# A change to a kernel

A Trainium2 kernel in Tile. Each change is traced through the code before it is run; then its result is given, and at the end why.

## The inputs

From the reference program:

~~~python
D_MODEL = 1024
BATCH = 1
SEQ = 1024
DEPTH = 1
RET_HEADS = 8
RET_DK = 64
RET_DV = 128
RET_CHUNK = 128
ROPE_BASE = 10000.0
SB_HEADS = 8
SB_DH = 64
SB_BLOCK = 128
PEER_HEADS = 8
N_KEYS = 128
N_EXPERTS = N_KEYS * N_KEYS
PEER_TOPK = 16
PEER_DKEY = 256
PEER_CHUNK = 128
EPS = 1e-6
RET_QK = RET_HEADS * RET_DK
RET_V = RET_HEADS * RET_DV
SB_W = SB_HEADS * SB_DH
IN_SIZES = (RET_QK, RET_QK, RET_V, RET_V, SB_W, SB_W, SB_W, D_MODEL, D_MODEL)
IN_WIDTH = sum(IN_SIZES)
kernel_name = 'hybrid_retention_stickbreak_peer'
_drawn_inputs = setup_inputs
def setup_inputs(seed: int = 0) -> dict:
    key = jax.random.key(seed)
    ks = jax.random.split(key, 17)
    f = jnp.float32
    nrm = lambda k, shape, s: jax.random.normal(k, shape, f) * s
    gain = lambda k, shape: 1.0 + 0.02 * jax.random.normal(k, shape, f)
    return {
        'x': jax.random.normal(ks[0], (BATCH, SEQ, D_MODEL), f),
        'norm_attn': gain(ks[1], (DEPTH, D_MODEL)),
        'w_in': nrm(ks[2], (DEPTH, D_MODEL, IN_WIDTH), D_MODEL ** -0.5),
        'ret_q_norm': gain(ks[3], (DEPTH, RET_DK)),
        'ret_k_norm': gain(ks[4], (DEPTH, RET_DK)),
        'ret_group_norm': gain(ks[5], (DEPTH, RET_V)),
        'sb_q_norm': gain(ks[6], (DEPTH, SB_DH)),
        'sb_k_norm': gain(ks[7], (DEPTH, SB_DH)),
        'w_branch_ret': nrm(ks[8], (DEPTH, RET_V, D_MODEL), RET_V ** -0.5),
        'w_branch_sb': nrm(ks[9], (DEPTH, SB_W, D_MODEL), SB_W ** -0.5),
        'w_out': nrm(ks[10], (DEPTH, D_MODEL, D_MODEL), D_MODEL ** -0.5),
        'norm_ffn': gain(ks[11], (DEPTH, D_MODEL)),
        'peer_w_q': nrm(ks[12], (DEPTH, D_MODEL, PEER_HEADS * PEER_DKEY), D_MODEL ** -0.5),
        'peer_sub_keys_1': nrm(ks[13], (DEPTH, N_KEYS, PEER_DKEY // 2), (PEER_DKEY // 2) ** -0.5),
        'peer_sub_keys_2': nrm(ks[14], (DEPTH, N_KEYS, PEER_DKEY // 2), (PEER_DKEY // 2) ** -0.5),
        'peer_u': nrm(ks[15], (DEPTH, N_EXPERTS, D_MODEL), D_MODEL ** -0.5),
        'peer_v': nrm(ks[16], (DEPTH, N_EXPERTS, D_MODEL), PEER_HEADS ** -0.5),
    }
def setup_inputs(seed=0):
    import zlib
    import numpy as np
    out = dict(_drawn_inputs(seed))
    spreads = {}
    factors = {'ret_q_norm': 3.516,
     'ret_k_norm': 11.625,
     'ret_group_norm': 10.359,
     'sb_q_norm': 22.538,
     'sb_k_norm': 25.818,
     'norm_ffn': 9.863}
    for name, (base, spread) in spreads.items():
        noise = np.random.default_rng([zlib.crc32(name.encode()), seed]).standard_normal(out[name].shape)
        drawn = base * np.exp(spread * noise) if base else spread * noise
        out[name] = __import__('jax').numpy.asarray(drawn.astype(out[name].dtype))
    for name, factor in factors.items():
        out[name] = (out[name] * factor).astype(out[name].dtype)
    return out
~~~

## The kernel

This version passes the check below.

~~~python
import math
from contextlib import ExitStack
import concourse.bass as bass
import concourse.tile as tile
from concourse import mybir
from concourse._compat import with_exitstack
F32 = mybir.dt.float32
F32R = mybir.dt.float32r
BF16 = mybir.dt.bfloat16
I32 = mybir.dt.int32
U32 = mybir.dt.uint32
AF = mybir.ActivationFunctionType
OP = mybir.AluOpType
AX = mybir.AxisListType
PSUM = bass.MemoryType.PSUM
DRAM = bass.MemoryType.DRAM
D = 1024
S = 1024
P = 128
KT = D // P
NB = S // P
H = 8
NKEY = 128
TOPK = 16
EPS = 1e-6
NCAND = [TOPK // (a + 1) for a in range(TOPK)]
OFFC = [sum(NCAND[:a]) for a in range(TOPK)]
NC_ALL = sum(NCAND)
PAIRS = [(a, a + 1, NCAND[a]) for a in range(8)] + [(8, 16, 1)]
C_RQ, C_RK, C_RV, C_RG, C_SQ, C_SK, C_SV, C_GA, C_GB = 0, 512, 1024, 2048, 3072, 3584, 4096, 4608, 5632
GROUPS = [(0, 3), (3, 6), (6, 8)]
FETCH = [0, 6, 7]
DENSE = [b for b in range(NB) if b not in FETCH]
def hpos(h):
    u = (h % 2) * 4 + h // 2
    return slice(u * P, (u + 1) * P)
TAIL = 28.0
GATES = 38.4
BEHIND = 40000
START, PACE = 100.0, 3.1
@with_exitstack
def layer(ctx: ExitStack, tc: tile.TileContext, a: dict, out: bass.AP, dbg=None, stop=None):
    nc = tc.nc
    V, A, G, T, DQ = nc.vector, nc.scalar, nc.gpsimd, nc.tensor, nc.sync
    dram = ctx.enter_context(tc.tile_pool(name="dram", bufs=1, space=DRAM))
    const = ctx.enter_context(tc.tile_pool(name="const", bufs=1))
    gat = ctx.enter_context(tc.tile_pool(name="gat", bufs=1))
    small = ctx.enter_context(tc.tile_pool(name="small", bufs=2))
    tl = ctx.enter_context(tc.tile_pool(name="tl", bufs=1))
    def load_const(pool, name, shape, dt=F32):
        t = pool.tile(shape, dt, name="c_" + name)
        DQ.dma_start(t, a[name])
        return t
    def row_bcast(pool, name, n):
        t = pool.tile([P, n], F32, name="b_" + name)
        DQ.dma_start(t, bass.AP(tensor=a[name].tensor, offset=a[name].offset, ap=[[0, P], [1, n]]))
        return t
    ident = load_const(const, "ident", [P, P])
    iota = load_const(const, "iota", [P, P])
    def per_block(name, shape):
        return [dram.tile(shape, F32, name=f"{name}{b}") for b in range(NB)]
    d_sq, d_sk, d_sv = (per_block(n, [P, 512]) for n in ("d_sq", "d_sk", "d_sv"))
    d_rq, d_rk = (per_block(n, [P, 512]) for n in ("d_rq", "d_rk"))
    d_rv, d_yn, d_x1, d_hn = (per_block(n, [P, D]) for n in ("d_rv", "d_yn", "d_x1", "d_hn"))
    d_sel = per_block("d_sel", [P, 3, P])
    ND = len(DENSE) * P
    d_hT = [[dram.tile([P, ND], F32, name=f"d_hT{u}_{k}") for k in range(KT)] for u in range(2)]
    d_G = dram.tile([P, P, ND], F32, name="d_G")
    ready = []
    g_idx = {b: gat.tile([P, P], I32, name=f"g_idx{b}") for b in FETCH}
    g_gate = {b: gat.tile([P, P], F32, name=f"g_gate{b}") for b in FETCH}
    SETS = {AF.Exp: "natural_log_exp_and_others", AF.Ln: "natural_log_exp_and_others",
            AF.Silu: "silu_and_others", AF.Sigmoid: "sigmoid_and_others",
            AF.Gelu_apprx_tanh: "gelu_apprx_tanh_and_others"}
    table = {"set": None, "load": None, "since": []}
    order = mybir.DependencyInfo(mybir.DependencyClass.NoSync, mybir.DependencyReason.DATA)
    def act(out, in_, func, **kw):
        s = SETS.get(func)
        if s is not None and s != table["set"]:
            load = A.preload_act_table_set(s)
            for n in table["since"]:
                tc.add_manual_dep(load.ins, n, order, reason="table")
            table.update(set=s, load=load.ins.name, since=[])
        i = A.activation(out=out, in_=in_, func=func, **kw)
        if s is not None:
            tc.add_manual_dep(i.ins, table["load"], order, reason="table")
            table["since"].append(i.ins.name)
        return i
    def rstd_of(ss, n, inv):
        m = small.tile([P, n], F32, name="rs_m")
        y = small.tile([P, n], F32, name="rs_y")
        t = small.tile([P, n], F32, name="rs_t")
        V.tensor_scalar(m, ss, inv, EPS, op0=OP.mult, op1=OP.add)
        act(out=t, in_=m, func=AF.Ln)
        act(out=y, in_=t, func=AF.Exp, scale=-0.5)
        for _ in range(2):
            V.tensor_tensor(t, y, y, op=OP.mult)
            V.tensor_tensor(t, t, m, op=OP.mult)
            V.tensor_scalar(t, t, -0.5, 1.5, op0=OP.mult, op1=OP.add)
            V.tensor_tensor(y, y, t, op=OP.mult)
        return y
    def mm3(o, l, r, start, stop):
        T.matmul(o, l[0], r[0], start=start, stop=False)
        T.matmul(o, l[0], r[1], start=False, stop=False)
        T.matmul(o, l[1], r[0], start=False, stop=stop)
    def mixed(*streams):
        had = [0.0] * len(streams)
        live = set(range(len(streams)))
        while live:
            i = min(live, key=lambda j: (had[j] / streams[j][1], j))
            try:
                c = next(streams[i][0])
            except StopIteration:
                live.discard(i)
                continue
            had[i] += c
            yield c
    def main():
        es = ExitStack()
        cb = es.enter_context(tc.tile_pool(name="cbase", bufs=1))
        hp = es.enter_context(tc.tile_pool(name="heap", bufs=1))
        ps = es.enter_context(tc.tile_pool(name="ps", bufs=1, space=PSUM))
        NW, NRAW, NB12, NT4, NK2 = 6, 4, 6, 8, 6
        def b12(shape, dt=F32, name="b12"):
            return hp.tile(shape, dt, name=name, tag="b12", bufs=NB12)
        def t4(shape, dt=F32, name="t4"):
            return hp.tile(shape, dt, name=name, tag="t4", bufs=NT4)
        def bank(tag="mm"):
            return ps.tile([P, 512], F32, name=tag, tag=tag, bufs={"mm": 2, "b": 3, "z": 2, "c": 1}[tag])
        s_gt = load_const(cb, "s_gt", [P, P])
        s_neg = load_const(cb, "s_neg", [P, P])
        dmask = load_const(cb, "dmask", [P, H, P])
        qdec = load_const(cb, "qdec", [P, 4, P])
        kdec = load_const(cb, "kdec", [P, H])
        cdec = load_const(cb, "cdec", [P, 4])
        g_attn = load_const(cb, "norm_attn", [P, KT])
        g_grp = load_const(cb, "ret_group_norm", [P, H])
        g_sq = load_const(cb, "sb_q_norm2", [P, 1])
        g_sk = load_const(cb, "sb_k_norm2", [P, 1])
        keys = (load_const(cb, "key1T", [P, NKEY]), load_const(cb, "key2T", [P, NKEY]))
        gq = row_bcast(cb, "ret_q_norm", 64)
        gk = row_bcast(cb, "ret_k_norm", 64)
        state = cb.tile([P, 4, P], F32, name="state")
        V.tensor_scalar(g_sq, g_sq, 0.125, None, op0=OP.mult)
        V.tensor_scalar(gk, gk, 0.125, None, op0=OP.mult)
        def split_w(src, kt):
            parts = []
            sv = src.rearrange("(k p) n -> p k n", p=P)
            for k0 in range(0, kt, 2):
                raw = hp.tile([P, 2, 256], F32, name="wraw", bufs=NRAW)
                hi = hp.tile([P, 2, 256], F32R, name="wh", bufs=NW)
                lo = hp.tile([P, 2, 256], F32R, name="wl", bufs=NW)
                DQ.dma_start(raw, sv[:, k0:k0 + 2])
                A.copy(hi, raw)
                (G if k0 % 4 else V).tensor_sub(lo, raw, hi)
                parts.append((hi, lo))
            return lambda k, c=slice(0, 256): tuple(t[:, k % 2, c] for t in parts[k // 2])
        def rms(rows, gain=None):
            nb = len(rows)
            ss = small.tile([P, nb], F32, name="n_ss")
            for i, x in enumerate(rows):
                sq = hp.tile([P, D], BF16, name="n_sq", tag="k2", bufs=NK2)
                act(out=sq, in_=x, func=AF.Square, accum_out=ss[:, i:i + 1])
            r = rstd_of(ss, nb, 1.0 / D)
            for i, x in enumerate(rows):
                if gain is None:
                    V.tensor_scalar(x, x, r[:, i:i + 1], None, op0=OP.mult)
                else:
                    V.scalar_tensor_tensor(x, x, r[:, i:i + 1], gain, op0=OP.mult, op1=OP.mult)
        def split_T(xs, gain, dst):
            n = len(xs) * P
            for k in range(KT):
                p = bank("b")
                for i, x in enumerate(xs):
                    T.transpose(p[:, i * P:(i + 1) * P], x[:, k * P:(k + 1) * P], ident)
                if gain is None:
                    A.copy(dst[0][:, k], p[:, :n])
                    V.tensor_tensor(dst[1][:, k], p[:, :n], dst[0][:, k], op=OP.subtract)
                else:
                    act(out=dst[0][:, k], in_=p[:, :n], func=AF.Copy, scale=gain[:, k:k + 1])
                    V.scalar_tensor_tensor(dst[1][:, k], p[:, :n], gain[:, k:k + 1], dst[0][:, k],
                                           op0=OP.mult, op1=OP.subtract)
        def rows_w(src, i, w):
            p = bank()[:, 0:256]
            c = slice(i * P, (i + 1) * P)
            for k in range(KT):
                mm3(p, (src[0][:, k, c], src[1][:, k, c]), w(k), k == 0, k == KT - 1)
            return p
        def cols_w(w, u, src, kt, p, n):
            c = slice(u * P, (u + 1) * P)
            for k in range(kt):
                mm3(p[:, :n], w(k, c), (src[0][:, k], src[1][:, k]), k == 0, k == kt - 1)
            return p
        def group(b0, b1):
            nb = b1 - b0
            nt = nb * P
            hl = lambda name, kt=KT: [b12([P, kt, nt], F32R, name=f"{name}{u}") for u in range(2)]
            rows = []
            for b in range(b0, b1):
                t = t4([P, D], name="x_in")
                DQ.dma_start(t, a["x"][b * P:(b + 1) * P])
                rows.append(t)
            xnT = hl("xnT")
            rms(rows)
            split_T(rows, g_attn, xnT)
            yield 5.0 * nb
            def rows_in(col, dst):
                for u in (0, 256):
                    w = split_w(a["w_in"][:, col + u:col + u + 256], KT)
                    for i in range(nb):
                        A.copy(dst[:, i, u:u + 256], rows_w(xnT, i, w))
            def qk(col, dst, gain=None):
                buf = b12([P, 2, nb, 8, 64], name="qk_buf")
                raw, sq = buf[:, 0], buf[:, 1]
                rr = raw.rearrange("p b h d -> p b (h d)")
                rows_in(col, rr)
                act(out=sq, in_=raw, func=AF.Square)
                ss = small.tile([P, nb * 8], F32, name="qk_ss")
                V.tensor_reduce(ss, sq.rearrange("p b h d -> p (b h) d"), axis=AX.X, op=OP.add)
                r = rstd_of(ss, nb * 8, 1.0 / 64)
                r3 = raw.rearrange("p b h d -> p (b h) d")
                V.tensor_tensor(r3, r3, r.unsqueeze(2).to_broadcast([P, nb * 8, 64]), op=OP.mult)
                if gain is None:
                    for i in range(nb):
                        DQ.dma_start(dst[b0 + i], rr[:, i])
                    return
                tab = t4([P, 4, nb, 64], name="rope")
                for u, n in enumerate(("cos", "sin")):
                    DQ.dma_start(tab[:, u], a[n][b0 * P:b1 * P].rearrange("(b p) d -> p b d", p=P))
                gb = gain.unsqueeze(1)
                V.tensor_tensor(tab[:, 2], tab[:, 0], gb.to_broadcast([P, nb, 64]), op=OP.mult)
                for lo, hi in ((0, 32), (32, 0)):
                    V.tensor_tensor(tab[:, 3, :, lo:lo + 32], tab[:, 1, :, lo:lo + 32],
                                    gb[:, :, hi:hi + 32].to_broadcast([P, nb, 32]), op=OP.mult)
                for i in range(nb):
                    cs, sn = (tab[:, 2 + u, i].unsqueeze(1).to_broadcast([P, 8, 64]) for u in range(2))
                    G.tensor_tensor(sq[:, i, :, 0:32], raw[:, i, :, 32:64], sn[:, :, 0:32], op=OP.mult)
                    G.tensor_tensor(sq[:, i, :, 32:64], raw[:, i, :, 0:32], sn[:, :, 32:64], op=OP.mult)
                    V.tensor_tensor(raw[:, i], raw[:, i], cs, op=OP.mult)
                    V.tensor_tensor(raw[:, i], raw[:, i], sq[:, i], op=OP.add)
                    DQ.dma_start(dst[b0 + i], rr[:, i])
            def vv(col, dst, c):
                raw = b12([P, nb, 512], name="vv")
                rows_in(col, raw)
                for i in range(nb):
                    DQ.dma_start(dst[b0 + i][:, c:c + 512], raw[:, i])
            for f in ((qk, C_SQ, d_sq), (qk, C_SK, d_sk), (vv, C_SV, d_sv, 0)):
                f[0](*f[1:])
                yield 5.2 * nb
            sbT = b12([P, 2, 4, nt], F32R, name="sbT")
            def stick():
                nk = b1
                for pr in range(4):
                    pc = slice(pr * P, (pr + 1) * P)
                    vp = t4([P, nk, P], name="vp")
                    for b in range(nk):
                        DQ.dma_start(vp[:, b], d_sv[b][:, pc])
                    kq = b12([P, 2 * nk * P + 4 * nt], F32R, name="kq")
                    kS = kq[:, 0:2 * nk * P].rearrange("p (h n) -> p h n", h=2)
                    qS = kq[:, 2 * nk * P:].rearrange("p (u h n) -> p u h n", u=2, h=2)
                    for hh in range(2):
                        hc = slice(pr * P + hh * 64, pr * P + hh * 64 + 64)
                        for src, nn, f0, isk in ((d_sk, nk, 0, True), (d_sq, nb, b0, False)):
                            for i0 in range(0, nn, 4):
                                n = min(4, nn - i0)
                                dup = hp.tile([P, 4, 2, 64], F32, name="dup", tag="k2", bufs=NK2)
                                for i in range(n):
                                    for r in range(2):
                                        DQ.dma_start(dup[:, i, r], src[f0 + i0 + i][:, hc])
                                p = bank("b")
                                for i in range(n):
                                    T.transpose(p[:, i * P:(i + 1) * P], dup[:, i].rearrange("p r d -> p (r d)"), ident)
                                c = slice(i0 * P, (i0 + n) * P)
                                pp = p[:, :n * P]
                                if isk:
                                    act(out=kS[:, hh, c], in_=pp, func=AF.Copy, scale=g_sk[:, 0:1])
                                    V.scalar_tensor_tensor(kS[64:, hh, c], pp[64:], g_sk[64:, 0:1], kS[64:, hh, c],
                                                           op0=OP.mult, op1=OP.subtract)
                                else:
                                    act(out=qS[:, 0, hh, c], in_=pp, func=AF.Copy, scale=g_sq[:, 0:1])
                                    V.scalar_tensor_tensor(qS[:, 1, hh, c], pp, g_sq[:, 0:1], qS[:, 0, hh, c],
                                                           op0=OP.mult, op1=OP.subtract)
                    yield 1.0
                    for i in range(nb):
                        b = b0 + i
                        wd = (b + 1) * P
                        dg = slice(b * P, wd)
                        ts = slice(i * P, (i + 1) * P)
                        wT = []
                        for hh in range(2):
                            zs = t4([P, D], name="zs")
                            l = t4([P, D], name="sl")
                            for c in range(0, wd, 512):
                                e = min(wd, c + 512)
                                z = bank("z")
                                T.matmul(z[:, :e - c], qS[:, 0, hh, ts], kS[:, hh, c:e], start=True, stop=False)
                                T.matmul(z[:, :e - c], qS[:, 1, hh, ts], kS[:, hh, c:e], start=False, stop=True)
                                A.copy(zs[:, c:e], z[:, :e - c])
                            zz, ll = zs[:, :wd], l[:, :wd]
                            act(out=ll, in_=zz, func=AF.Abs)
                            act(out=ll, in_=ll, func=AF.Exp, scale=-1.0)
                            act(out=ll, in_=ll, func=AF.Ln, bias=1.0)
                            V.scalar_tensor_tensor(ll, zz, 0.0, ll, op0=OP.max, op1=OP.add)
                            V.tensor_tensor(l[:, dg], l[:, dg], s_gt, op=OP.mult)
                            V.tensor_tensor_scan(ll[:, ::-1], ll[:, ::-1], ll[:, ::-1], 0.0, op0=OP.add, op1=OP.bypass)
                            V.tensor_tensor(ll, zz, ll, op=OP.subtract)
                            V.tensor_tensor(l[:, dg], l[:, dg], s_neg, op=OP.add)
                            act(out=ll, in_=ll, func=AF.Exp)
                            w = zs.rearrange("p (j t) -> p j t", t=P)
                            for j0 in range(0, b + 1, 4):
                                n = min(4, b + 1 - j0)
                                p = bank("b")
                                for j in range(n):
                                    T.transpose(p[:, j * P:(j + 1) * P], l[:, (j0 + j) * P:(j0 + j + 1) * P], ident)
                                A.copy(w[:, j0:j0 + n], p[:, :n * P].rearrange("p (j t) -> p j t", t=P))
                            wT.append(w)
                        o = bank("c")[:, :P]
                        for j in range(b + 1):
                            for hh in range(2):
                                r = slice(hh * 64, hh * 64 + 64)
                                T.matmul(o[r], vp[:, j, r], wT[hh][:, j], start=j == 0, stop=j == b)
                        A.copy(sbT[:, 0, pr, ts], o)
                        V.tensor_tensor(sbT[:, 1, pr, ts], o, sbT[:, 0, pr, ts], op=OP.subtract)
                        yield 2.0 + 0.3 * (b + 1)
            def other():
                for f in ((qk, C_RQ, d_rq, gq), (qk, C_RK, d_rk, gk), (vv, C_RV, d_rv, 0),
                          (vv, C_RV + 512, d_rv, 512)):
                    f[0](*f[1:])
                    yield 5.2 * nb
                for i in range(nb):
                    b = b0 + i
                    rqk = t4([P, 2, 512], name="rqk")
                    rv = t4([P, D], name="rv")
                    DQ.dma_start(rqk[:, 0], d_rq[b])
                    DQ.dma_start(rqk[:, 1], d_rk[b])
                    DQ.dma_start(rv, d_rv[b])
                    rkd = hp.tile([P, H, 64], F32, name="rkd", tag="k2", bufs=NK2)
                    G.tensor_tensor(rkd, rqk[:, 1].rearrange("p (h d) -> p h d", d=64),
                                    kdec.unsqueeze(2).to_broadcast([P, H, 64]), op=OP.mult)
                    rqT = hp.tile([P, 4, P], F32, name="rqT", tag="k2", bufs=NK2)
                    rkT = hp.tile([P, 4, P], F32, name="rkT", tag="k2", bufs=NK2)
                    qdT = hp.tile([P, 4, P], F32, name="qdT", tag="k2", bufs=NK2)
                    for u, dst in ((0, rqT), (1, rkT)):
                        p = bank("b")
                        for r in range(4):
                            T.transpose(p[:, r * P:(r + 1) * P], rqk[:, u, r * P:(r + 1) * P], ident)
                        pv = p.rearrange("p (r t) -> p r t", t=P)
                        A.copy(dst, pv)
                        if b and not u:
                            V.tensor_tensor(qdT, pv, qdec, op=OP.mult)
                    mv = small.tile([P, H, 2], F32, name="mv")
                    sT = []
                    for e in range(2):
                        r = slice(64 * e, 64 * e + 64)
                        sc = bank("z")
                        for u in range(4):
                            T.matmul(sc[:, u * P:(u + 1) * P], rkT[r, u], rqT[r, u], start=True, stop=True)
                        sT.append(hp.tile([P, 4, P], F32, name="sT", tag="k2", bufs=NK2))
                        V.tensor_tensor(sT[e], sc.rearrange("p (u t) -> p u t", t=P),
                                        dmask[:, 4 * e:4 * e + 4], op=OP.mult)
                    ys = []
                    for e in range(2):
                        r = slice(64 * e, 64 * e + 64)
                        y = bank("b")
                        ys.append(y)
                        for u in range(4):
                            h = 2 * u + e
                            yo = y[:, u * P:(u + 1) * P]
                            T.matmul(yo, sT[e][:, u], rv[:, h * P:(h + 1) * P], start=True, stop=not b)
                            if b:
                                T.matmul(yo, qdT[r, u], state[r, u], start=False, stop=True)
                            st = small.tile([P, 6], F32, name="bst", bufs=4)
                            V.bn_stats(st, yo)
                            V.bn_aggr(mv[:, h], st)
                    yn = t4([P, D], name="y_n")
                    var = small.tile([P, H], F32, name="var")
                    V.tensor_copy(var, mv[:, :, 1])
                    rs = rstd_of(var, H, 1.0)
                    for h in range(H):
                        V.tensor_scalar(yn[:, h * P:(h + 1) * P], ys[h % 2][:, (h // 2) * P:(h // 2 + 1) * P],
                                        mv[:, h, 0:1], rs[:, h:h + 1], op0=OP.subtract, op1=OP.mult)
                    DQ.dma_start(d_yn[b], yn)
                    if b < NB - 1:
                        kv = bank("c")
                        for h in range(H):
                            r = slice(64 * (h % 2), 64 * (h % 2) + 64)
                            T.matmul(kv[r, (h // 2) * P:(h // 2 + 1) * P], rkd[:, h], rv[:, h * P:(h + 1) * P],
                                     start=True, stop=True)
                        for r in range(4):
                            kvr = kv[:, r * P:(r + 1) * P]
                            if b == 0:
                                V.tensor_copy(state[:, r], kvr)
                            else:
                                V.scalar_tensor_tensor(state[:, r], state[:, r], cdec[:, r:r + 1], kvr,
                                                       op0=OP.mult, op1=OP.add)
                    yield 8.0
            yield from mixed((stick(), 4 * (1 + nb * (2.3 + 0.3 * b1))), (other(), nb * (4 * 5.2 + 8)))
            mixT = hl("mixT")
            def branch(wsrc, src, kt, gcol, more):
                for d in range(KT):
                    if d % 2 == 0:
                        wg = split_w(a["w_in"][:, gcol + d * P:gcol + d * P + 256], KT)
                        w = split_w(wsrc[:, d * P:d * P + 256], kt)
                    pg = cols_w(wg, d % 2, xnT, KT, bank(), nt)
                    sg = t4([P, nt], name="sig")
                    act(out=sg, in_=pg[:, :nt], func=AF.Sigmoid)
                    pb = cols_w(w, d % 2, src, kt, bank("z"), nt)
                    m0, m1 = (m[:, d] for m in mixT)
                    V.tensor_tensor(sg, sg, pb[:, :nt], op=OP.mult)
                    if more:
                        V.tensor_tensor(sg, sg, m0.bitcast(F32), op=OP.add)
                        V.tensor_tensor(sg, sg, m1.bitcast(F32), op=OP.add)
                    A.copy(m0, sg)
                    G.tensor_tensor(m1, sg, m0, op=OP.subtract)
                    yield 2.6 * nb if more else 1.95 * nb
            yield from branch(a["w_branch_sb"], (sbT[:, 0], sbT[:, 1]), 4, C_GB, False)
            retT = hl("retT")
            for h in range(H):
                if h % 2 == 0:
                    w = split_w(a["w_in"][:, C_RG + h * P:C_RG + h * P + 256], KT)
                    yn = t4([P, nb, 2, P], name="y_n2")
                    for i in range(nb):
                        DQ.dma_start(yn[:, i].rearrange("p h d -> p (h d)"), d_yn[b0 + i][:, h * P:h * P + 256])
                p = cols_w(w, h % 2, xnT, KT, bank(), nt)
                sl = t4([P, nt], name="silu")
                act(out=sl, in_=p[:, :nt], func=AF.Silu)
                pt = bank("b")
                for i in range(nb):
                    T.transpose(pt[:, i * P:(i + 1) * P], yn[:, i, h % 2], ident)
                V.scalar_tensor_tensor(sl, pt[:, :nt], g_grp[:, h:h + 1], sl, op0=OP.mult, op1=OP.mult)
                A.copy(retT[0][:, h], sl)
                G.tensor_tensor(retT[1][:, h], sl, retT[0][:, h], op=OP.subtract)
                yield 1.35 * nb
            yield from branch(a["w_branch_ret"], retT, 8, C_GA, True)
            xs = []
            for i in range(nb):
                t = t4([P, D], name="x_in2")
                DQ.dma_start(t, a["x"][(b0 + i) * P:(b0 + i + 1) * P])
                xs.append(t)
            for c in range(0, D, 256):
                w = split_w(a["w_out"][:, c:c + 256], KT)
                for i in range(nb):
                    V.tensor_tensor(xs[i][:, c:c + 256], xs[i][:, c:c + 256], rows_w(mixT, i, w), op=OP.add)
                yield 2.6 * nb
            for i, t in enumerate(xs):
                DQ.dma_start(d_x1[b0 + i], t)
            gf = t4([P, D], name="gf")
            DQ.dma_start(gf, bass.AP(tensor=a["norm_ffn"].tensor, offset=a["norm_ffn"].offset, ap=[[0, P], [1, D]]))
            rms(xs, gf)
            for i, t in enumerate(xs):
                DQ.dma_start(d_hn[b0 + i], t)
            if stop == "base":
                return
            hT = hl("hT")
            split_T(xs, None, hT)
            mine = [b for b in DENSE if b0 <= b < b1]
            if mine:
                at, n, fr = DENSE.index(mine[0]) * P, len(mine) * P, (mine[0] - b0) * P
                for u in range(2):
                    for k in range(KT):
                        DQ.dma_start(d_hT[u][k][:, at:at + n], hT[u][:, k, fr:fr + n].bitcast(F32))
            yield 3.0 * nb
            val = tl.tile([P, nb, 2, H, TOPK], F32, name="val")
            ind = tl.tile([P, nb, 2, H, TOPK], U32, name="ind")
            for q in range(2 * H):
                if q % 2 == 0:
                    w = split_w(a["peer_w_q"][:, q * P:q * P + 256], KT)
                qT = hp.tile([P, nt], F32, name="qT", tag="k2", bufs=NK2)
                A.copy(qT, cols_w(w, q % 2, hT, KT, bank(), nt)[:, :nt])
                p = bank("z")
                for i in range(nb):
                    T.matmul(p[:, i * P:(i + 1) * P], qT[:, i * P:(i + 1) * P], keys[q % 2], start=True, stop=True)
                for i in range(nb):
                    sc = p[:, i * P:(i + 1) * P]
                    v = val[:, i, q % 2, q // 2]
                    x = ind[:, i, q % 2, q // 2]
                    rest = small.tile([P, NKEY], F32, name="rest")
                    V.max(out=v[:, 0:8], in_=sc)
                    V.max_index(out=x[:, 0:8], in_max=v[:, 0:8], in_values=sc)
                    V.match_replace(out=rest, in_to_replace=v[:, 0:8], in_values=sc, imm_value=-3e38)
                    V.max(out=v[:, 8:16], in_=rest)
                    V.max_index(out=x[:, 8:16], in_max=v[:, 8:16], in_values=rest)
                yield 1.55 * nb
            def tail():
                indf = ind.bitcast(F32)
                V.tensor_copy(indf.rearrange("p b u h k -> p (b u h k)"), ind.rearrange("p b u h k -> p (b u h k)"))
                for i in range(nb):
                    b = b0 + i
                    cc = tl.tile([P, 2, H, NC_ALL], F32, name="cand")
                    cs, ci = cc[:, 0], cc[:, 1]
                    v1, v2 = val[:, i, 0], val[:, i, 1]
                    x1, x2 = indf[:, i, 0], indf[:, i, 1]
                    for k0, k1, n in PAIRS:
                        o = slice(OFFC[k0], OFFC[k0] + n * (k1 - k0))
                        if k1 - k0 == 1:
                            e = (v1[:, :, k0:k1].to_broadcast([P, H, n]), v2[:, :, 0:n])
                            f = (x1[:, :, k0:k1].to_broadcast([P, H, n]), x2[:, :, 0:n])
                        else:
                            e = (v1[:, :, k0:k1], v2[:, :, 0:1].to_broadcast([P, H, k1 - k0]))
                            f = (x1[:, :, k0:k1], x2[:, :, 0:1].to_broadcast([P, H, k1 - k0]))
                        V.tensor_tensor(cs[:, :, o], e[0], e[1], op=OP.add)
                        V.scalar_tensor_tensor(ci[:, :, o], f[0], float(NKEY), f[1], op0=OP.mult, op1=OP.add)
                    ts = small.tile([P, H, TOPK], F32, name="ts", bufs=1)
                    pos = small.tile([P, H, TOPK], U32, name="pos", bufs=1)
                    for h in range(H):
                        rest = small.tile([P, NC_ALL], F32, name="rest2")
                        V.max(out=ts[:, h, 0:8], in_=cs[:, h])
                        V.max_index(out=pos[:, h, 0:8], in_max=ts[:, h, 0:8], in_values=cs[:, h])
                        V.match_replace(out=rest, in_to_replace=ts[:, h, 0:8], in_values=cs[:, h], imm_value=-3e38)
                        V.max(out=ts[:, h, 8:16], in_=rest)
                        V.max_index(out=pos[:, h, 8:16], in_max=ts[:, h, 8:16], in_values=rest)
                    gt = small.tile([P, H, TOPK], F32, name="gt", bufs=1)
                    sm = small.tile([P, H], F32, name="sm")
                    V.tensor_tensor(gt, ts, ts[:, :, 0:1].to_broadcast([P, H, TOPK]), op=OP.subtract)
                    A.activation(out=gt, in_=gt, func=AF.Exp)
                    V.tensor_reduce(sm, gt, axis=AX.X, op=OP.add)
                    V.reciprocal(sm, sm)
                    gg = g_gate[b] if b in FETCH else gt.rearrange("p h k -> p (h k)")
                    V.tensor_tensor(gg.rearrange("p (h k) -> p h k", k=TOPK), gt,
                                    sm.unsqueeze(2).to_broadcast([P, H, TOPK]), op=OP.mult)
                    posf = small.tile([P, H, TOPK], F32, name="posf", bufs=1)
                    V.tensor_copy(posf, pos)
                    idx = small.tile([P, H, TOPK], F32, name="idx", bufs=1)
                    yield 10.0
                    for h in range(H):
                        for k in range(TOPK):
                            eq = small.tile([P, NC_ALL], F32, name="eq", bufs=4)
                            V.scalar_tensor_tensor(eq, iota[:, 0:NC_ALL], posf[:, h, k:k + 1], ci[:, h],
                                                   op0=OP.is_equal, op1=OP.mult, accum_out=idx[:, h, k:k + 1])
                        if h % 2:
                            yield 4.0
                    if b in FETCH:
                        V.tensor_copy(g_idx[b], idx.rearrange("p h k -> p (h k)"))
                        ready.append(b)
                        yield 2.0
                        continue
                    ii = small.tile([P, 2, P], I32, name="ii", bufs=1)
                    V.tensor_copy(ii[:, 0], idx.rearrange("p h k -> p (h k)"))
                    V.tensor_single_scalar(ii[:, 1], ii[:, 0], NKEY - 1, op=OP.bitwise_and)
                    V.tensor_single_scalar(ii[:, 0], ii[:, 0], 7, op=OP.logical_shift_right)
                    jf = small.tile([P, 2, P], F32, name="jf", bufs=1)
                    V.tensor_copy(jf, ii)
                    p = bank("b")
                    T.transpose(p[:, 0:P], jf[:, 0], ident)
                    T.transpose(p[:, P:2 * P], jf[:, 1], ident)
                    T.transpose(p[:, 2 * P:3 * P], gg, ident)
                    sl = small.tile([P, 3, P], F32, name="sl3", bufs=1)
                    A.copy(sl, p[:, 0:3 * P].rearrange("p (u t) -> p u t", t=P))
                    DQ.dma_start(d_sel[b], sl)
                    yield 2.0
            tails.append(tail())
        def hot(blocks, tb, stage_of, bank_of, sel_of, o1_of, o2_of):
            for b in blocks:
                sel = sel_of()
                DQ.dma_start(sel, d_sel[b])
                for s0 in range(0, P, tb):
                    stage = stage_of()
                    for t0 in range(s0, s0 + tb, 8):
                        o2 = o2_of()
                        if t0 // 8 % 2:
                            for u in range(8):
                                act(out=o2[:, u], in_=iota, func=AF.Abs, scale=-1.0, bias=sel[:, 1, t0 + u:t0 + u + 1])
                            act(out=o2, in_=o2, func=AF.Relu, scale=-1.0, bias=1.0)
                        else:
                            V.tensor_tensor(o2, iota.unsqueeze(1).to_broadcast([P, 8, P]),
                                            sel[:, 1, t0:t0 + 8].unsqueeze(2).to_broadcast([P, 8, P]), op=OP.is_equal)
                        for h0 in (0, 4):
                            p = bank_of()
                            o1 = o1_of()
                            for u in range(4):
                                t = t0 + h0 + u
                                V.tensor_scalar(o1[:, u], iota, sel[:, 0, t:t + 1], sel[:, 2, t:t + 1],
                                                op0=OP.is_equal, op1=OP.mult)
                                T.matmul(p[:, u * P:(u + 1) * P], o2[:, h0 + u], o1[:, u], start=True, stop=True)
                            A.copy(stage[:, :, t0 - s0 + h0:t0 - s0 + h0 + 4], p.rearrange("p (u i) -> p i u", i=P))
                        yield 2.4
                    at = DENSE.index(b) * P + s0
                    DQ.dma_start(d_G[:, :, at:at + tb].rearrange("i j t -> j i t"), stage)
        def early_hot(b0, b1):
            return hot([b for b in DENSE if b0 <= b < b1], 16,
                       lambda: hp.tile([P, P, 16], F32, name="stage", bufs=1), lambda: bank("b"),
                       lambda: hp.tile([P, 3, P], F32, name="sel"),
                       lambda: hp.tile([P, 4, P], F32, name="o1", tag="k2", bufs=NK2),
                       lambda: hp.tile([P, 8, P], F32, name="o2"))
        tails = []
        side = fetch(FETCH[:1], hp, 2)
        for gi, (b0, b1) in enumerate(GROUPS):
            streams = [(group(b0, b1), 149.0 * (b1 - b0))]
            if gi:
                k0, k1 = GROUPS[gi - 1]
                def behind(t):
                    yield from t
                    if stop is None:
                        yield from early_hot(k0, k1)
                nd = len([b for b in DENSE if k0 <= b < k1])
                streams.append((behind(tails.pop()), TAIL * (k1 - k0) + GATES * nd))
            for cost in mixed(*streams):
                if FETCH[0] in ready and stop is None:
                    with tc.high_priority(offset=-BEHIND):
                        next(side, None)
        if tails:
            for _ in tails.pop():
                pass
        if stop is None:
            with tc.high_priority(offset=-BEHIND):
                for _ in side:
                    pass
        es.close()
        if stop in ("base", "route"):
            return
        with ExitStack() as g:
            kp = g.enter_context(tc.tile_pool(name="dk", bufs=1))
            nbd = len(DENSE)
            CH = 4
            TH = ND // 2 if ND > 512 else ND
            hT = [kp.tile([P, KT, ND], F32R, name=f"dhT{u}") for u in range(2)]
            for k in range(KT):
                for u in range(2):
                    DQ.dma_start(hT[u][:, k].bitcast(F32), d_hT[u][k])
            y = kp.tile([P, nbd, D], F32, name="y")
            for b in range(nbd):
                DQ.dma_start(y[:, b], d_x1[DENSE[b]])
            up = g.enter_context(tc.tile_pool(name="du", bufs=2))
            ps = g.enter_context(tc.tile_pool(name="dps", bufs=2, space=PSUM))
            g.enter_context(tc.manual_schedule(engines={mybir.EngineType.Pool, mybir.EngineType.DVE,
                                                        mybir.EngineType.Activation}))
            side = fetch(FETCH[1:], up, 4)
            due = -START
            def pace(cost):
                nonlocal due
                due += cost
                while due > 0:
                    due -= PACE
                    next(side, None)
            def split(name, src, bufs):
                raw = up.tile([P, D], F32, name="raw", bufs=3)
                hi = up.tile([P, D], F32R, name=name + "h", bufs=bufs)
                lo = up.tile([P, D], F32R, name=name + "l", bufs=bufs)
                DQ.dma_start(raw, src)
                A.copy(hi, raw)
                G.tensor_sub(lo, raw, hi)
                return hi, lo
            def split_u(c):
                hi, lo = split("u", a["peer_uT"][c].rearrange("p k e -> p (k e)"), 2)
                return [t.rearrange("p (k e) -> p k e", e=P) for t in (hi, lo)]
            def products(u):
                p = ps.tile([P, 1024], F32, name="h")
                for k in range(KT):
                    for j, t0 in enumerate(range(0, ND, TH)):
                        mm3(p[:, j * 512:j * 512 + TH], (u[0][:, k], u[1][:, k]),
                            (hT[0][:, k, t0:t0 + TH], hT[1][:, k, t0:t0 + TH]), k == 0, k == KT - 1)
                return p
            def gated(c, p):
                gg = up.tile([P, ND], F32, name="gg")
                DQ.dma_start(gg, d_G[c])
                ga = up.tile([P, ND], F32, name="ga", bufs=1)
                ah = up.tile([P, ND], F32R, name="ah", bufs=CH + 1)
                al = up.tile([P, ND], F32R, name="al", bufs=CH + 1)
                for j, t0 in enumerate(range(0, ND, TH)):
                    act(out=ga[:, t0:t0 + TH], in_=p[:, j * 512:j * 512 + TH], func=AF.Gelu_apprx_tanh)
                V.tensor_tensor(ga, ga, gg, op=OP.mult)
                A.copy(ah, ga)
                V.tensor_tensor(al, ga, ah, op=OP.subtract)
                return ah, al
            def outs(parts):
                for b in range(nbd):
                    bs = slice(b * P, (b + 1) * P)
                    for f in range(2):
                        p = ps.tile([P, 512], F32, name="yo", bufs=4)
                        ds = slice(f * 512, f * 512 + 512)
                        for u, ((ah, al), (vh, vl)) in enumerate(parts):
                            mm3(p, (ah[:, bs], al[:, bs]), (vh[:, ds], vl[:, ds]), u == 0, u == len(parts) - 1)
                        V.tensor_tensor(y[:, b, ds], y[:, b, ds], p, op=OP.add)
                        pace(0.65 * len(parts))
            parts, last = [], None
            u = split_u(0)
            for c in range(NKEY + 1):
                if c < NKEY:
                    v = split("v", a["peer_v"][c * P:(c + 1) * P], CH + 1)
                    un = split_u(c + 1) if c + 1 < NKEY else None
                    p = products(u)
                    u = un
                if last is not None:
                    parts.append((gated(c - 1, last[0]), last[1]))
                last = (p, v)
                pace(1.4 * nbd)
                if len(parts) == CH:
                    outs(parts)
                    parts = []
            for b in range(nbd):
                DQ.dma_start(out[DENSE[b] * P:(DENSE[b] + 1) * P], y[:, b])
            for _ in side:
                pass
    def fetch(blocks, pool, bufs):
        todo = [(b, u, s) for b in blocks for u in range(2) for s in range(P)]
        rows = []
        def load():
            if not todo:
                return
            b, u, s = todo.pop(0)
            t = pool.tile([P, D], F32, name="row", bufs=bufs)
            G.indirect_dma_start(out=t, out_offset=None, in_=a["peer_v" if u else "peer_u"],
                                 in_offset=bass.IndirectOffsetOnAxis(ap=g_idx[b][:, s:s + 1], axis=0))
            rows.append(t)
        for b in blocks:
            x = gat.tile([P, D], F32, name="g_hn", tag="g_x")
            DQ.dma_start(x, d_hn[b])
            h = gat.tile([P, P], F32, name="g_h")
            for s in range(P):
                while len(rows) < bufs and todo:
                    load()
                t = rows.pop(0)
                V.scalar_tensor_tensor(t, t, 1.0, x, op0=OP.mult, op1=OP.mult, accum_out=h[:, s:s + 1])
                yield
            u = gat.tile([P, P], F32, name="g_u")
            V.tensor_tensor(u, h, h, op=OP.mult)
            V.tensor_scalar(u, u, 0.044715, 1.0, op0=OP.mult, op1=OP.add)
            V.tensor_tensor(u, u, h, op=OP.mult)
            V.tensor_scalar(u, u, -50.0, None, op0=OP.max)
            A.activation(out=u, in_=u, func=AF.Exp, scale=-2.0 * 0.7978845608028654)
            V.tensor_scalar(u, u, 1.0, None, op0=OP.add)
            V.reciprocal(u, u)
            V.tensor_tensor(h, h, u, op=OP.mult)
            V.tensor_tensor(h, h, g_gate[b], op=OP.mult)
            acc = gat.tile([P, D], F32, name="g_acc", tag="g_x")
            DQ.dma_start(acc, d_x1[b])
            for s in range(P):
                while len(rows) < bufs and todo:
                    load()
                t = rows.pop(0)
                V.scalar_tensor_tensor(acc, t, h[:, s:s + 1], acc, op0=OP.mult, op1=OP.add)
                yield
            DQ.dma_start(out[b * P:(b + 1) * P], acc)
    main()
    if dbg:
        for nm, t in (("d_sq", d_sq), ("d_sk", d_sk), ("d_sv", d_sv), ("d_rq", d_rq), ("d_rk", d_rk), ("d_rv", d_rv),
                      ("x1", d_x1), ("hn", d_hn)):
            for b in range(NB):
                if nm in dbg:
                    DQ.dma_start(dbg[nm][b * P:(b + 1) * P], t[b])
def host_arrays(inp):
    import numpy as np
    f = np.float32
    c = np.ascontiguousarray
    r = {}
    r["x"] = inp["x"][0]
    r["w_in"] = inp["w_in"][0]
    for n in ("w_branch_ret", "w_branch_sb", "w_out", "peer_w_q"):
        r[n] = inp[n][0]
    r["norm_attn"] = c(inp["norm_attn"][0].reshape(KT, P).T)
    r["norm_ffn"] = inp["norm_ffn"][0]
    r["ret_group_norm"] = c(inp["ret_group_norm"][0].reshape(H, P).T)
    for n in ("sb_q_norm", "sb_k_norm"):
        r[n + "2"] = c(np.concatenate([inp[n][0], inp[n][0]]).reshape(P, 1))
    for n in ("ret_q_norm", "ret_k_norm"):
        r[n] = inp[n][0]
    r["key1T"] = c(inp["peer_sub_keys_1"][0].T)
    r["key2T"] = c(inp["peer_sub_keys_2"][0].T)
    r["peer_uT"] = c(inp["peer_u"][0].reshape(NKEY, P, KT, P).transpose(0, 3, 2, 1))
    r["peer_u"] = inp["peer_u"][0]
    r["peer_v"] = inp["peer_v"][0]
    i = np.arange(P)
    r["ident"] = np.eye(P, dtype=f)
    r["s_gt"] = (i[:, None] > i[None, :]).astype(f)
    r["iota"] = c(np.broadcast_to(i.astype(f), (P, P)))
    r["s_neg"] = np.where(i[:, None] > i[None, :], 0, -1e30).astype(f)
    lg = np.log1p(-np.exp2(-5.0 - np.arange(H)))
    df = i[None, :] - i[:, None]
    dm = np.where(df[:, None] >= 0, np.exp(lg[None, :, None] * np.maximum(df, 0)[:, None]), 0)
    r["dmask"] = c(dm[:, [0, 2, 4, 6, 1, 3, 5, 7]].astype(f))
    qd = np.exp(lg[:, None] * (i + 1.0)[None])
    r["qdec"] = c(np.repeat(qd.reshape(4, 2, P).transpose(1, 0, 2), 64, axis=0).astype(f))
    r["kdec"] = c(np.exp(lg[None, :] * (P - 1.0 - i)[:, None]).astype(f))
    r["cdec"] = c(np.repeat(np.exp(lg * P).reshape(4, 2).T, 64, axis=0).astype(f))
    fr = (10000.0 ** (-np.arange(32, dtype=f) / f(32))).astype(f)
    ang = (np.arange(S, dtype=f)[:, None] * fr[None]).astype(np.float64)
    co, si = np.cos(ang), np.sin(ang)
    r["cos"] = c(np.concatenate([co, co], 1).astype(f))
    r["sin"] = c(np.concatenate([-si, si], 1).astype(f))
    return r
def kernel(**inputs):
    import numpy as np
    import concourse.bacc as bacc
    from concourse.bass_utils import run_bass_kernel_spmd
    nc = bacc.Bacc("TRN2", target_bir_lowering=False, num_devices=1)
    arrays, aps = {}, {}
    for name, v in host_arrays(inputs).items():
        v = np.ascontiguousarray(v)
        arrays["in_" + name] = v
        aps[name] = nc.dram_tensor("in_" + name, v.shape, mybir.dt.from_np(v.dtype), kind="ExternalInput").ap()
    out = nc.dram_tensor("out_dram", (S, D), F32, kind="ExternalOutput").ap()
    with tile.TileContext(nc) as tc:
        layer(tc, aps, out)
    r = run_bass_kernel_spmd(nc, [arrays], core_ids=[0])
    return r.results[0]["out_dram"].reshape(1, S, D)
~~~

## The check

Each version is built for the chip and then run in the instruction-level simulator with its race detector on. The run must end, and the outputs must be finite and agree with the reference within bounds. A version can fail by a data race, a semaphore race, a deadlock, NaN or inf, wrong values, a read of memory that it has not written, or a refusal by the build. The simulator fills memory that was never written with NaN and refuses most reads of bytes that still belong to an earlier tile. Tile gives a tile its slot at its first write; tiles of one tag take their slots in the order in which the code first writes them, while other ready work may be reordered; a deadlock over slots is found when the kernel is built.

## Change 1, to the kernel above

~~~diff
--- before.py
+++ after.py
@@ -36,7 +36,7 @@
     return slice(u * P, (u + 1) * P)
 TAIL = 28.0
 GATES = 38.4
-BEHIND = 40000
+FETCHES = [110, 146]
 START, PACE = 100.0, 3.1
 @with_exitstack
 def layer(ctx: ExitStack, tc: tile.TileContext, a: dict, out: bass.AP, dbg=None, stop=None):
@@ -584,6 +584,11 @@
                        lambda: hp.tile([P, 8, P], F32, name="o2"))
         tails = []
         side = fetch(FETCH[:1], hp, 2)
+        def steps(n):
+            for _ in range(n):
+                if next(side, 1):
+                    return
+                yield 1.0
         for gi, (b0, b1) in enumerate(GROUPS):
             streams = [(group(b0, b1), 149.0 * (b1 - b0))]
             if gi:
@@ -594,17 +599,15 @@
                         yield from early_hot(k0, k1)
                 nd = len([b for b in DENSE if k0 <= b < k1])
                 streams.append((behind(tails.pop()), TAIL * (k1 - k0) + GATES * nd))
-            for cost in mixed(*streams):
-                if FETCH[0] in ready and stop is None:
-                    with tc.high_priority(offset=-BEHIND):
-                        next(side, None)
+                if stop is None:
+                    streams.append((steps(FETCHES[gi - 1]), FETCHES[gi - 1]))
+            for _ in mixed(*streams):
+                pass
         if tails:
             for _ in tails.pop():
                 pass
-        if stop is None:
-            with tc.high_priority(offset=-BEHIND):
-                for _ in side:
-                    pass
+        for _ in side if stop is None else ():
+            pass
         es.close()
         if stop in ("base", "route"):
             return
~~~

### Trace

1. The hunks, in order.
 - Constants: `BEHIND = 40000` goes and `FETCHES = [110, 146]` comes. No buffer is touched.
 - After `side = fetch(FETCH[:1], hp, 2)`: a new generator `steps(n)` calls `next(side, 1)` up to n times. It advances `fetch`, which touches tag "row" in `hp` (2 slots), `g_x`, `g_h`, `g_u`, `g_idx[0]`, `g_gate[0]`, `d_hn[0]`, `d_x1[0]`, the tables `peer_u` and `peer_v`, and `out`.
 - Group loop: `if FETCH[0] in ready and stop is None` with its `high_priority` block goes. `steps(FETCHES[gi - 1])` joins `streams` with weight `FETCHES[gi - 1]`.
 - End: the drain of `side` stays, without the priority offset.

2. Names and arithmetic. `FETCHES[gi - 1]` is evaluated inside `if gi:`, so gi = 1 gives 110 and gi = 2 gives 146. `BEHIND` has no remaining use in the printed code. `fetch` yields a bare `yield`, hence None, so `if next(side, 1): return` falls through on a live generator and returns only on exhaustion. For one block there are 128 + 128 = 256 yields, and 110 + 146 = 256. The last `DQ.dma_start(out[...], acc)` lies after the 256th yield, and the closing `for _ in side if stop is None else ():` runs it. No step is lost or repeated.

3. Does `mixed` accept the new stream? `steps` yields 1.0 with a weight of 110, and `had[i] += c` takes a number. The key is `(had[j] / streams[j][1], j)`, so ties go to the lower index. The stream order is 0 = `group(3, 6)`, 1 = `behind(...)`, 2 = `steps(110)`. The types are sound.

4. What did the removed guard supply? `ready` receives block 0 only in `tail()`, directly after `V.tensor_copy(g_idx[b], idx...)`. The old `if FETCH[0] in ready` therefore kept the first `next(side)` after the index write in program order. After the change `ready` is still appended, but no printed line reads it. Does another line hold `fetch` back? Its body starts with `x = gat.tile(...)`, `DQ.dma_start(x, d_hn[b])`, `h = gat.tile(...)`, and then `load()`. None of those tests readiness, so the protection now depends entirely on the order `mixed` produces.

5. First trips of `mixed` for gi = 1. The weights are 149 * 3 = 447 for the group; 28 * 3 + 38.4 * 2 = 160.8 for `behind`, since blocks 1 and 2 are dense; and 110 for `steps`.
 - Trip 1: all ratios are 0, so index 0 runs and yields 5.0 * 3 = 15, ratio 0.034.
 - Trip 2: indices 1 and 2 are at 0, so index 1 runs. `tail()` processes block 0 up to `yield 10.0`, ratio 10 / 160.8 = 0.062.
 - Trip 3: index 2 is at 0, so `steps` runs for the first time.
 At trip 3 `tail()` has allocated `idx` but has not entered the loop that fills it.

6. What does trip 3 issue? In `fetch`, `x` is loaded from `d_hn[0]`. That was written in group 0, which was drained alone when gi was 0, so it is valid. Then `while len(rows) < bufs and todo: load()` runs twice. Each load issues `G.indirect_dma_start(... in_offset=bass.IndirectOffsetOnAxis(ap=g_idx[b][:, s:s + 1], axis=0))` with b = 0 and s = 0, then s = 1. Who writes `g_idx[0]` before that? The creating line `g_idx = {b: gat.tile(...)}` writes nothing. The only writer is `V.tensor_copy(g_idx[b], idx...)` in `tail()`.

7. When is that writer reached? It stands in the sixth `next` of the tail: one yield of 10.0, four of 4.0 (h = 1, 3, 5, 7), then the copy and `yield 2.0`. Before the sixth call, had = 26 and the ratio is 26 / 160.8 = 0.1617. `steps` runs whenever (n - 1) / 110 is the smallest ratio, so its calls with had 0 to 17 (17 / 110 = 0.1545) all come before that. Eighteen steps are traced first. With two loads in the first call and one in each later call, 19 gathers read columns 0 to 18 of `g_idx[0]` ahead of its write.

8. Could the scheduler repair this by moving the copy first? Dependencies are recorded per instruction from the access history in traced order. A read traced before the write gives at most a write-after-read edge, which holds the copy behind the gather; it never makes the gather wait. Nothing in `fetch` adds a manual edge. The gather thus has no producer on any schedule. The tile also gets its slot only at its first write, which had not been traced. Whether this is refused at that point or the simulator meets NaN-filled bytes used as row offsets, the fault is a read of a tile never written. The same bytes taken as row numbers could also fall outside the 16384 expert rows, which is of the same kind.

9. `g_gate[0]`, at a middle trip. It is read after the 128th step of `fetch`, in `V.tensor_tensor(h, h, g_gate[b], ...)`. The first group supplies only 110 steps, so this read falls in gi = 2. The tail for block 0 ends in gi = 1 and writes `g_gate[0]` before its first yield. This order holds.

10. Slots. Tag "row" has 2 slots; each tile is filled by the Pool queue's gather and released by the Vector multiply that reads it. The third load is traced after the first row's reader, because `rows.pop(0)` and the operation precede the next call's `load()`. `g_x` alternates between `x` and `acc` with one slot, and `acc` is first written after the 128 reads of `x`. No cycle over slots appears. Tags and shapes are unchanged, so there is no growth in space.

11. PSUM and priority. `fetch` uses no PSUM bank, so the removed offset opens no new bank conflict. Priority is not an ordering that correctness needed: the data edges stay with the tiles. `d_x1[0]` is read in gi = 2 and was written in gi = 0.

12. Weighing. The one certain fault is in steps 5 to 7: the first gather of block 0's expert rows takes its indices from `g_idx[0]` before any write to it, on every schedule. It is not a race, since the writer is ordered, but after the reader. The forecast is a failure by reading never-written memory. A refusal at build time is the less likely label for the same fault, and NaN or wrong values could only come later.

Verdict before the run: it reads memory that it has not written, or goes out of bounds (chance of passing: 3 in 100).

### Result

The version read memory that it had not written, or went out of bounds.

~~~text
RuntimeError: Attempt to read data for sbuf tensor g_idx0_170 (id: 8) accessed memory that's uninitialized
~~~

## Trying a fix

Steps 4 to 7 found this fault. `g_idx0_170` is the name the message gives the tile `g_idx[0]`, and "uninitialized" says that nothing had written the bytes read when the simulator ran the gather; 170 and id 8 only identify the tensor. The repair must hold `steps` until block 0 is in `ready`.

~~~diff
--- before.py
+++ after.py
@@ -586,4 +586,6 @@
         side = fetch(FETCH[:1], hp, 2)
         def steps(n):
+            while FETCH[0] not in ready:
+                yield 1.0
             for _ in range(n):
                 if next(side, 1):
~~~

`ready` gains block 0 directly after the traced write of `g_idx[0]`, so every gather now follows its producer. The 18 early trips only wait and add cost, which lets `tail()` advance, so the loop ends. The 110 and 146 real steps remain. The new risk is a fault that the first one hid, from normal priority and the new interleaving; slots, space and data edges argue against it. Chance of passing: 89 in 100.

The patched version passed the check.

The run confirms that waiting on `ready` closes the unwritten read and that no second fault stood behind it in the simulator; the patched version was not run on a chip. The patch cures the fault. The first 18 turns of `steps` in the second group pass become waits, while all 110 and 146 real steps stay in `mixed`.

## Why change 1 failed

A dependency follows traced order, so a write traced later cannot feed a gather traced earlier. Before the change, `if FETCH[0] in ready` stood in front of each `next(side, None)` in the group loop, and `ready.append(b)` comes after the copy; weights in `mixed` promise no such order. A chip would be harmed, by the code: the gathers would take whatever bytes lie in the index tile as expert rows. Not run.

The trace in hindsight. Steps 4 to 7 decided it. Recounted, the trips and the 18 early calls in steps 5 to 7 hold, as do the total of 256 in step 2 and the gate read in step 9. Step 8 left open whether the build would refuse or the simulator would meet unwritten bytes; the result settles it as a read of uninitialized SBUF, with no out-of-range row reported.

To carry over. When a readiness test around a generator is replaced by weighted interleaving, run the interleaver's first trips by hand and check that each tile the generator reads, here the gather's index tile, is written earlier in traced order.
